# A change to a kernel

A Trainium2 kernel in raw Bass. Each change is traced through the code before it is run; then its result is given, and at the end why.

## The inputs

From the reference program:

~~~python
D_MODEL = 1024
BATCH = 1
SEQ = 256
DEPTH = 2
D_FF = 2816
DN_HEADS = 4
DN_HEAD_DIM = 128
DN_KEY_DIM = DN_HEADS * DN_HEAD_DIM
DN_VAL_DIM = DN_HEADS * DN_HEAD_DIM
DN_CONV = 4
DN_CHUNK = 64
CV_CHANNELS = 512
CV_KERNEL = 31
MLA_HEADS = 4
MLA_Q_LORA = 384
MLA_KV_LORA = 256
MLA_NOPE = 128
MLA_ROPE = 64
MLA_V = 128
ATTN_BLOCK = 128
ROPE_THETA = 10000.0
N_BRANCHES = 3
DEEPNORM_ALPHA = (2 * DEPTH) ** 0.25
DEEPNORM_BETA = (8 * DEPTH) ** -0.25
NORM_EPS = 1e-5
IN_SIZES = (DN_KEY_DIM, DN_KEY_DIM, DN_VAL_DIM, DN_VAL_DIM, DN_HEADS, DN_HEADS,
            2 * CV_CHANNELS, MLA_Q_LORA, MLA_KV_LORA, MLA_ROPE, N_BRANCHES * D_MODEL)
D_IN = sum(IN_SIZES)
N_MIXERS = 2
CONV_WIDTH = 3
ATTN_GROUPS = ((128, 1), (512, 4), (2048, 16))
N_GROUPS = len(ATTN_GROUPS)
HEADS_PER_GROUP = 5
HEAD_DIM = 64
ATTN_WIDTH = N_GROUPS * HEADS_PER_GROUP * HEAD_DIM
N_EXPERTS = 8
TOP_K = 2
D_FF_EXPERT = 2816
RMS_EPS = 1e-6
N_EVEN = (DEPTH + 1) // 2
N_ODD = DEPTH // 2
def setup_inputs(seed=0):
    out = dict(first_inputs(seed))
    for name, value in second_inputs(seed + 1).items():
        if name != "x":
            out[name + "_2"] = value
    return out
def setup_inputs(seed=0):
    import zlib
    import numpy as np
    out = dict(_drawn_inputs(seed))
    spreads = {}
    factors = {'b_gate': 8.0,
     'dn_a_log': 2.888,
     'dn_norm_w': 18.223,
     'cv_glu_b': 7.794,
     'cv_dw_b': 6.033,
     'cv_ln_g': 8.0,
     'cv_ln_b': 8.0,
     'cv_b_pw2': 4.579,
     'mla_q_norm_w': 8.0,
     'mla_kv_norm_w': 8.0}
    for name, (base, spread) in spreads.items():
        noise = np.random.default_rng([zlib.crc32(name.encode()), seed]).standard_normal(out[name].shape)
        drawn = base * np.exp(spread * noise) if base else spread * noise
        out[name] = jnp.asarray(drawn.astype(out[name].dtype))
    for name, factor in factors.items():
        out[name] = (out[name] * factor).astype(out[name].dtype)
    return out
~~~

## The kernel

This version passes the check below. Parts that the changes do not touch are left out, as marked.

~~~python
from contextlib import ExitStack
import numpy as np
import concourse.bass as bass
from concourse import mybir
F32 = mybir.dt.float32
F32R = mybir.dt.float32r
I32 = mybir.dt.int32
ALU = mybir.AluOpType
ACT = mybir.ActivationFunctionType
AX = mybir.AxisListType
P = 128
SEQ, D, DEPTH = 256, 1024, 2
TT = SEQ // P
KD = D // P
FF, FSTEP = 2816, 256
NS = FF // FSTEP
FB = FSTEP // P
HEADS, HD, CHUNK = 4, 128, 64
CV, TAPS = 512, 31
CB = CV // P
QL, KVL, NOPE, ROPE, VD = 384, 256, 128, 64, 128
# ... lines 22 to 24 left out
LN_EPS, RMS_EPS, L2_EPS = 1e-5, 1e-6, 1e-6
# ... lines 26 to 40 left out
FFN_LAYER = 2 * NS
MIX_USES = 20
LN_LAYER = 3
ROW_GATE, ROW_CONV, ROW_GLU, ROW_DWB, ROW_LNG, ROW_LNB, ROW_PW, ROW_QN, ROW_KVN, ROWS = (
# ... lines 45 to 72 left out
COLUMN_USES, ROW_USES = (1, 2, 3, 4, 8, 9, 10, 11, 12, 13), (5, 6)
BRANCH_USES, OUT_USES = (14, 16, 17), (18, 19)
SPLIT_USES = sorted(COLUMN_USES + ROW_USES + BRANCH_USES + OUT_USES)
# ... lines 76 to 78 left out
OUT_PARTS = 10
SECOND_COLUMNS, SECOND_ROWS = (1, 2, 3, 4, 5), (9, 10, 11, 12, 13)
SECOND_SPLITS = SECOND_COLUMNS + SECOND_ROWS
# ... lines 82 to 107 left out
PANEL_WORDS = max(sum(-(-rows // P) * cols for _, rows, cols in [(m, r, c) for m, _, r, _, c in pieces])
# ... lines 109 to 116 left out
def build(nc, a, out):
    with ExitStack() as ctx:
# ... lines 119 to 122 left out
        def v3(tile, at, *dims):
            n = int(np.prod(dims))
            piece = tile[:, at:at + n]
            if len(dims) == 1:
                return piece
            names = "abcd"[:len(dims)]
            return piece.rearrange(f"p ({' '.join(names)}) -> p {' '.join(names)}", **dict(zip(names, dims)))
        weights_at = -(-nc.sbuf_base // 32) * 32
        gate_w = sb("gate_w", [P, KD, FSTEP])
        up_w = sb("up_w", [P, KD, FSTEP])
        down_w = sb("down_w", [P, FB, D])
# ... lines 134 to 147 left out
        pcol = sb("pcol", [P, ROWS])
# ... lines 149 to 173 left out
        panel_rest = [nc.alloc_sbuf_tensor_at(f"panel_rest{i}", [P, PANEL_WORDS], F32R, offset=panel_at[i]) for i in range(2)]
# ... lines 175 to 179 left out
        banks = ctx.enter_context(nc.psum_tensor("banks", [P, 8, 512], F32))
        acc = banks[:, 0:4, :].rearrange("p (t n) c -> p t (n c)", t=TT)
        act_t = v3(ffn_tmp, FB * SEQ, FB, SEQ)
        mod_w = v3(mod_unit, 0, KD, MOD_COLS)
        def parts(at, step, *dims):
            return [v3(ffn_arena, at + j * step, *dims) for j in range(2)]
# ... lines 186 to 191 stand in the diff
            return (cols // P, D) if name[0] == "d" else (KD, cols)
        def expert_tile(name, rest=False):
            dims = expert_shape(name)
            if name == "d5":
                return v3(mod_rest if rest else mod_sum, 1024, *dims)
# ... lines 197 to 207 left out
        inv_t = v3(arena, 7168, TT, HEADS, P)
        v_beta = v3(arena, 8192, TT, HEADS, HD)
# ... lines 210 to 222 left out
        k_dec = v3(arena, 15408, TT, HEADS, HD)
        oT_parts = [v3(ffn_arena, at, HEADS, SEQ) for at in (15408, 2048)]
        qk_sq = v3(arena, 16432, 4, HEADS, HD)
        u_tok = v3(arena, 16432, TT, HEADS, HD)
        wT = v3(arena, 17456, TT, HEADS, P)
        states = [v3(arena, 18480, HEADS, HD), v3(arena, 13360, HEADS, HD)]
# ... lines 229 to 234 left out
        cvT = v3(mod_unit, 1024, CB, SEQ)
        cv_parts = parts(2048, 1024, CB, SEQ)
# ... lines 237 to 243 left out
        q_rot = v3(arena, 9472, TT, HEADS, ROPE)
        qrT = v3(arena, 9984, 2, SEQ)
        k_rot = v3(arena, 10496, TT, 2, ROPE)
        krT = v3(arena, 10752, SEQ)
# ... lines 248 to 251 left out
        moT_parts = [v3(ffn_arena, at, HEADS, SEQ) for at in (15104, 6144)]
# ... lines 253 to 309 left out
        gate_in, up_in, down_in, mod_in = sem("gate_in"), sem("up_in"), sem("down_in"), sem("mod_in")
        gate_done, up_done, down_done = sem("gate_done"), sem("up_done"), sem("down_done")
        gate_high, up_high, down_high = sem("gate_high"), sem("up_high"), sem("down_high")
        gate_low, up_low, down_low = sem("gate_low"), sem("up_low"), sem("down_low")
# ... lines 314 to 335 left out
        join_done, uw_done, uw_copied = sem("join_done"), sem("uw_done"), sem("uw_copied")
        read_done, v_new_ready, o_done, o_copied = sem("read_done"), sem("v_new_ready"), sem("o_done"), sem("o_copied")
        write_done, state_ready = sem("write_done"), sem("state_ready")
        o_var, o_std, o_ready, o_turned = sem("o_var"), sem("o_std"), sem("o_ready"), sem("o_turned")
        out_high, out_low = sem("out_high"), sem("out_low")
# ... lines 341 to 343 left out
        y_done, y_merged = sem("y_done"), sem("y_merged")
        lora_var, lora_std, lora_norm, lora_turned, lora_ready = (
            sem("lora_var"), sem("lora_std"), sem("lora_norm"), sem("lora_turned"), sem("lora_ready"))
        up_pair, up_taken, qv_done, v_taken, q_rotated = sem("up_pair"), sem("up_taken"), sem("qv_done"), sem("v_taken"), sem("q_rotated")
        rot_turned, rot_ready = sem("rot_turned"), sem("rot_ready")
        score_done, max_ready, exp_ready, prob_ready = sem("score_done"), sem("max_ready"), sem("exp_ready"), sem("prob_ready")
        probT_done, probT_ready, mo_done = sem("probT_done"), sem("probT_ready"), sem("mo_done")
# ... lines 351 to 370 left out
        def expert_done(i, name, before=False):
            return i * E_LOADS + load_number(name) + 1 - (E_LOADS if before else 0)
        def expert_half(i, name, h, before=False):
# ... lines 374 to 616 left out
        def _(pool):
# ... lines 618 to 654 left out
            for l in range(DEPTH):
                pool.wait_ge(z_taken, l + 1)
# ... lines 657 to 667 stand in the diff
            for g in range(AG):
# ... lines 669 to 671 left out
        mm = nc.tensor.matmul
        def turn(out, tile):
            k = tile.shape[0]
            return nc.tensor.transpose(out, tile, ident[0:k, 0:k])
# ... lines 676 to 685 left out
        def ffn_gate(pe, n, s, ffn_in=ffn_in):
            pe.wait_ge(gate_low, n + s + 2)
            pe.wait_ge(silu_done, n + s + 1)
            ffn_in(4, gate_parts).then_inc(gate_done, 1)
# ... lines 690 to 693 left out
        def down_block(units, weights, f, t, start, stop):
            for c in range(2):
# ... lines 696 to 704 stand in the diff
                    for f in range(FB):
                        last = down_block(units, weights, f, t, False, s == NS - 1 and f == FB - 1)
                    if t == TT - 1:
                        last.then_inc(down_done, 1)
                    elif s == NS - 1:
                        last.then_inc(tile_done, 1)
        def ffn_down(pe, n, s, first=False, final=False, units=unit_parts, weights=down_parts, width=SEQ):
            pe.wait_ge(down_low, n + s + 2)
            pe.wait_ge(act_ready, n + s + 1)
            for f in range(FB):
# ... lines 715 to 721 stand in the diff
            ffn_gate(pe, n, 1)
            ffn_up(pe, n, 1)
            ffn_down(pe, n, 0, first=True)
            with pe.Fori(2, NS - 1) as s:
                ffn_gate(pe, n, s)
                ffn_up(pe, n, s)
# ... lines 728 to 734 stand in the diff
                for t in range(TT):
# ... lines 736 to 740 left out
        def expert_in_pe(pe, i, name, bank, skipped=0, first=False):
# ... lines 742 to 750 left out
        def expert_gate_pe(pe, i, s, step, first=False):
# ... lines 752 to 845 left out
        act_fn = nc.scalar.activation
        def panel_high(act, n, s, landed_, done, tile, weights, high):
            act.wait_ge(landed_, (n + s) * 16 + 16)
            act.wait_ge(done, n + s + 1)
            for half in halves(tile):
                act_fn(weights[0][:, half, :], tile[:, half, :], ACT.Copy).then_inc(high, 1)
# ... lines 852 to 872 left out
        def silu_act(act, n, s, width):
# ... lines 874 to 884 stand in the diff
                    down_act(act, n, s)
                act.wait_ge(unit_ready, n + s + 2)
                act_fn((last_unit_parts if final else unit_parts)[0], act_t, ACT.Copy).then_inc(unit_high, 1)
            up_act(act, n, 0)
            with act.Fori(0, NS - 1) as s:
                step(s)
            step(NS - 1, True)
        def expert_high_act(act, i, name, skipped=0, which=(0, 1)):
            loads, own = slot_loads(name)
            extra = 1 if E_SLOT[name] in (E_SLOT["g0"], E_SLOT["u0"]) else 0
            tile, high = expert_tile(name), expert_high(name)
            at = E_ORDER.index(name) - 3
            whole = E_ORDER[at] in E_NARROW and name not in E_NARROW
            for h in which:
# ... lines 899 to 902 left out
                act_fn(high[:, half, :], tile[:, half, :], ACT.Copy).then_inc(expert_hi, 1 if h else 1 + skipped)
        def expert_silu_act(act, i, s, step, width):
            act.wait_ge(expert_used, expert_half(i, f"g{s}", 1))
            act.wait_ge(unit_ready, step + 1)
            act_fn(ffn_tmp[:, 0:width], banks[:, 4, 0:width], ACT.Silu).then_inc(silu_done, 1)
# ... lines 908 to 912 left out
        def expert_act(act, i, weigh_act, gathered_act, slots_act, last=False):
# ... lines 914 to 944 left out
        def std_act(act, m, eps, tiles=range(TT)):
            for t in tiles:
                act.wait_ge(var_ready, m * TT - TT + t + 1)
                act_fn(spread[:, t, 0:1], moments[:, t, 1:2], ACT.Sqrt, bias=eps).then_inc(std_ready, 1)
# ... lines 949 to 965 left out
        def panel_low(dve, n, s, high, tile, weights, low):
            for i, half in enumerate(halves(tile)):
                dve.wait_ge(high, (n + s) * 2 + i + 1)
                last = tt(weights[1][:, half, :], tile[:, half, :], weights[0][:, half, :].bitcast(F32), ALU.subtract)
            last.then_inc(low, 1)
        def gate_vec(dve, n, s):
            panel_low(dve, n, s, gate_high, gate_w, gate_parts, gate_low)
# ... lines 973 to 976 left out
        def x_low_vec(dve, f, x=x_parts, width=SEQ):
            for i, half in enumerate(halves(HT)):
                dve.wait_ge(x_high, f * 2 + i + 1)
                tt(x[1][:, half, :], HT[:, half, 0:width], x[0][:, half, :].bitcast(F32), ALU.subtract).then_inc(x_low, 1)
        def turned_vec(dve, f):
            dve.wait_ge(x_high, f * 2 + 1)
            tt(x_parts[1][:, :, 0:P], turned_tile(0), x_parts[0][:, :, 0:P].bitcast(F32), ALU.subtract).then_inc(x_low, 1)
            dve.wait_ge(x_half, f + 1)
            tt(x_parts[1][:, 0:4, P:], turned_tile(1)[:, 0:4, :], x_parts[0][:, 0:4, P:].bitcast(F32), ALU.subtract)
            dve.wait_ge(x_high, f * 2 + 2)
            tt(x_parts[1][:, 4:8, P:], turned_tile(1)[:, 4:8, :], x_parts[0][:, 4:8, P:].bitcast(F32), ALU.subtract).then_inc(x_low, 1)
        def unit_vec(dve, n, s, width):
# ... lines 989 to 995 stand in the diff
                if m is not None and not final:
                    mod_vec(dve, m, s + 1, bass.ds(s * MOD_COLS + MOD_COLS, MOD_COLS))
                elif m is not None:
                    mod_vec(dve, m, NS, slice(NS * MOD_COLS, 3 * D))
# ... lines 1000 to 1006 stand in the diff
                    down_vec(dve, n, s)
                units = last_unit_parts if final else unit_parts
                dve.wait_ge(unit_high, n + s + 1)
                tt(units[1], act_t, units[0].bitcast(F32), ALU.subtract).then_inc(act_ready, 1)
            up_vec(dve, n, 0)
            if m is not None:
                mod_vec(dve, m, 0, slice(0, MOD_COLS))
            gate_vec(dve, n, 1)
            unit_vec(dve, n, 0, FB * SEQ)
            up_vec(dve, n, 1)
            if m is not None:
                mod_vec(dve, m, 1, slice(MOD_COLS, 2 * MOD_COLS))
            down_vec(dve, n, 0)
            dve.wait_ge(unit_high, n + 1)
            tt(unit_parts[1], act_t, unit_parts[0].bitcast(F32), ALU.subtract).then_inc(act_ready, 1)
            with dve.Fori(1, NS - 1) as s:
                step(s)
            step(NS - 1, True)
        def expert_low_vec(dve, i, name, skipped=0, which=(0, 1)):
            tile, rest, high = expert_tile(name), expert_tile(name, True), expert_high(name)
            for h in which:
                half = halves(tile)[h]
                dve.wait_ge(expert_hi, (E_AT + expert_done(i, name)) * 2 - 1 + h)
                tt(rest[:, half, :], tile[:, half, :], high[:, half, :].bitcast(F32), ALU.subtract).then_inc(expert_lo, 1 if h else 1 + skipped)
# ... lines 1031 to 1039 left out
        def expert_vec(dve, i, last=False):
# ... lines 1041 to 1096 left out
        def mixer_pe(pe, l):
# ... lines 1098 to 1104 left out
            def half_ready(q):
                pe.wait_ge(half_low, l * MIX_HALVES + q + 1)
                return mix_half(q)[:0:-1]
# ... lines 1108 to 1249 left out
            for t in range(TT):
                for b in range(CB):
                    last = turn(banks[:, 4 + t, b * P:(b + 1) * P], cv_acc[:, b, t * P:(t + 1) * P])
            last.then_inc(cv_turned, 1)
# ... lines 1254 to 1260 stand in the diff
            last.then_inc(uw_done, 1)
# ... lines 1262 to 1266 left out
            def out_half(bank, use, src, j, half):
                weights = half_ready(2 * SPLIT_USES.index(use) + j // 2)
                b = 2 * (j % 2) + half
                for k in range(4):
                    last = split_mm(banks[:, bank + j, half * SEQ:(half + 1) * SEQ], [w[:, k, b * P:(b + 1) * P] for w in weights],
                                    [v[:, k, :] for v in src], k == 0, k == 3)
                return last
# ... lines 1274 to 1300 stand in the diff
                for h in range(HEADS):
                    if c:
# ... lines 1303 to 1309 stand in the diff
                bank = (0, 0, 1, 2, 2)[b]
                at = (0, SEQ, 0, 0, SEQ)[b]
                for t in range(TT):
                    last = turn(banks[:, bank, at + t * P:at + (t + 1) * P], lora[:, t, b * P:(b + 1) * P])
# ... lines 1314 to 1331 left out
            for j in range(4):
                pe.wait_ge(y_merged, l * 12 + j + 1)
                src, w, kb = (cqT, uq_h, QB) if j < 2 else (ckvT, ukv_h, KVB)
                for half in range(2):
                    h = 2 * (j % 2) + half
                    for k in range(kb):
# ... lines 1338 to 1357 stand in the diff
                if t == 0:
                    return banks[:, 4 + 3 * (h % 2), (h // 2) * P:(h // 2 + 1) * P]
                return banks[:, 5 + h % 2, (h // 2) * SEQ:(h // 2 + 1) * SEQ]
            for two in range(2):
# ... lines 1362 to 1369 left out
            pe.wait_ge(out_low, l * OUT_PARTS + 4)
# ... lines 1371 to 1374 left out
            for h in range(HEADS):
                for i in range(3):
                    src = first_s[:, h, :] if i == 0 else second_s[:, h, (i - 1) * P:i * P]
                    last = turn(banks[:, 4 + (h * 3 + i) // 4, ((h * 3 + i) % 4) * P:((h * 3 + i) % 4 + 1) * P], src)
            last.then_inc(probT_done, 1)
# ... lines 1380 to 1392 stand in the diff
                    for k in range(4):
                        if t == 0 and k % 2 == 0:
                            half_ready(2 * SPLIT_USES.index(18 + i) + k // 2)
                            pe.wait_ge(out_low, l * OUT_PARTS + 6 + (4 * i + k) // 2 + 1)
                        weights = mix_half(2 * SPLIT_USES.index(18 + i) + k // 2)[:0:-1]
# ... lines 1398 to 1402 left out
        def param_act(act, l):
# ... lines 1404 to 1406 left out
            act_fn(dwcol[:, 0:TAPS * CB], banks[:, 5, P:P + TAPS * CB], ACT.Copy).then_inc(param_ready, 1)
        def mixer_act(act, l):
            def copy(out, src):
                return act_fn(out, src, ACT.Copy)
            def flat(ap):
                return ap.rearrange("p a b -> p (a b)")
            def high(q):
# ... lines 1414 to 1416 left out
                else:
                    act.wait_ge(panel_in_second[use % 2], l * SECOND_LAYER[use % 2] + 16 * (sum(u % 2 == use % 2 for u in SPLIT_USES[:q // 2]) + 1))
                if 11 <= q < 15:
                    act.wait_ge(half_used, l * 4 + q - 10)
                elif 27 <= q < 30:
                    act.wait_ge(y_done, l * 12 + 2 * (q - 26))
# ... lines 1423 to 1429 stand in the diff
                copy(dst, raw_).then_inc(half_high, 1)
            def gate_pair(i):
                act.wait_ge(pair_done, l * 22 + (i if i < 19 else 22))
                for half in range(2):
                    b = 2 * (i - 11) + half
                    dst = HT[:, b - KD, :] if KD <= b < 2 * KD else gates[:, b, :]
                    last = act_fn(dst, banks[:, 4 + i % 4, half * SEQ:(half + 1) * SEQ], ACT.Sigmoid,
                                  bias=pcol[:, ROW_GATE + b:ROW_GATE + b + 1])
                last.then_inc(pair_taken, 1)
            act.drain()
            copy(x_parts[0], HT[:]).then_inc(half_high, 1)
# ... lines 1441 to 1445 left out
            for i in range(6):
                act.wait_ge(pair_done, l * 22 + i + 1)
                copy(raw[:, 2 * i:2 * i + 2, 4:260], banks[:, 4 + i % 4, :].rearrange("p (a b) -> p a b", a=2)).then_inc(pair_taken, 1)
# ... lines 1449 to 1451 left out
            for i in range(6, 10):
                act.wait_ge(pair_done, l * 22 + i + 1)
                for half in range(2):
                    b = 2 * (i - 6) + half
                    dst = glu_a[:, b, :] if b < CB else glu_s[:, b - CB, :]
                    last = act_fn(dst, banks[:, 4 + i % 4, half * SEQ:(half + 1) * SEQ], ACT.Identity if b < CB else ACT.Sigmoid,
                                  bias=pcol[:, ROW_GLU + b:ROW_GLU + b + 1])
# ... lines 1459 to 1530 left out
            for i in range(5):
                for t in range(TT):
# ... lines 1533 to 1535 left out
                    copy(turn_b[:, t, :, :].rearrange("p h c -> p (h c)"), banks[:, t, :]).then_inc(turn_copied, 1)
# ... lines 1537 to 1541 left out
                    gate_pair(18 + i)
            act.wait_ge(lora_var, l + 1)
# ... lines 1544 to 1566 stand in the diff
                dst = cqT[:, b, :] if b < QB else ckvT[:, b - QB, :]
                last = act_fn(dst, banks[:, bank, at:at + SEQ], ACT.Identity, scale=pcol[:, ROW_QN + b:ROW_QN + b + 1], bias=0.0)
            last.then_inc(lora_ready, 1)
            act.wait_ge(o_var, l + 1)
            act_fn(o_scale, o_sum, ACT.Sqrt, scale=1.0 / HD, bias=LN_EPS).then_inc(o_std, 1)
# ... lines 1572 to 1574 left out
            for t in range(TT):
                last = copy(v_tok[:, t, :], banks[:, t, :])
            last.then_inc(v_taken, 1)
            for j in range(4):
# ... lines 1579 to 1590 stand in the diff
                for i, tile in enumerate((first_s, second_s)):
                    c = 4 * i + h
                    last = act_fn(tile[:, h, :], tile[:, h, :], ACT.Exp, scale=MLA_SCALE, bias=s_max[:, c:c + 1], accum_out=s_sum[:, c:c + 1])
            act.drain().then_inc(exp_ready, 1)
            high(29)
            act.wait_ge(probT_done, l + 1)
# ... lines 1597 to 1605 stand in the diff
                act.wait_ge(y_merged, l * 12 + 8 + j + 1)
                copy(merged_parts[0][:, 2 * j:2 * j + 2, :], merged[:, 2 * j:2 * j + 2, :]).then_inc(out_high, 1)
            high(32)
            high(33)
        def mixer_vec(dve, l):
# ... lines 1611 to 1614 left out
            def low(first, last):
                for q in range(first, last):
                    raw_, rest, high = mix_half(q)
                    dve.wait_ge(half_high, l * MIX_SPLITS + q + 2)
                    tt(rest, raw_, high.bitcast(F32), ALU.subtract).then_inc(half_low, 1)
            dve.wait_ge(half_high, l * MIX_SPLITS + 1)
            tt(x_parts[1], HT[:], x_parts[0].bitcast(F32), ALU.subtract).then_inc(mix_low, 1)
# ... lines 1622 to 1663 left out
            def taps(first, last):
                for j in range(first, last):
                    dve.drain()
                    for b in range(CB):
                        w = dwcol[:, CB * j + b:CB * j + b + 1]
                        src = glu_pad[:, b, 2 + j:2 + j + SEQ]
                        if j == 0:
                            ts(cv_acc[:, b, :], src, w, pcol[:, ROW_DWB + b:ROW_DWB + b + 1], ALU.mult, ALU.add)
                        else:
                            stt(cv_acc[:, b, :], src, w, cv_acc[:, b, :], ALU.mult, ALU.add)
# ... lines 1674 to 1682 stand in the diff
            dve.drain()
# ... lines 1684 to 1753 left out
            tt(inv8, one(ident[:]).to_broadcast([P, TT * HEADS, P]), inv8, ALU.subtract).then_inc(inv_start, 1)
# ... lines 1755 to 1770 left out
            for i in range(5):
# ... lines 1772 to 1774 left out
                for t in range(TT):
                    dve.wait_ge(join_done, l * 10 + 2 * i + t + 1)
                    if i < 4:
                        f = inv[:, t, :, :].rearrange("p h c -> p (h c)")
# ... lines 1779 to 1788 stand in the diff
            dve.wait_ge(cv_turned, l + 1)
# ... lines 1790 to 1807 left out
            low(24, 25)
# ... lines 1809 to 1814 stand in the diff
                    b = 2 * j + half
                    last = stt(merged[:, b, :], banks[:, 4 + j, half * SEQ:(half + 1) * SEQ], pcol[:, ROW_PW + b:ROW_PW + b + 1],
                               HT[:, b, :], ALU.add, ALU.mult)
                last.then_inc(y_merged, 1)
            for c in range(4):
                t, r = c // 2, slice((c % 2) * CHUNK, (c % 2 + 1) * CHUNK)
                if c:
# ... lines 1822 to 1845 stand in the diff
            sq8 = square.rearrange("p t (h c) -> p (t h) c", h=HEADS)
# ... lines 1847 to 1859 left out
            def merge(j, first_y, first_gate, bank):
                dve.wait_ge(y_done, l * 12 + first_y + j + 1)
# ... lines 1862 to 1864 left out
                tt(m, m, branch, ALU.add).then_inc(y_merged, 1)
# ... lines 1866 to 1884 left out
            dve.drain().then_inc(q_rotated, 1)
            low(27, 28)
            for i in range(2):
                two = slice(2 * i, 2 * i + 2)
# ... lines 1889 to 1911 left out
            low(29, 30)
# ... lines 1913 to 1919 stand in the diff
            merge(0, 8, 2 * KD, 4)
# ... lines 1921 to 1936 left out
        def _(pe):
# ... lines 1938 to 1944 left out
            turn(banks[:, 3, 160:164], small[0:2 * TT, 192:192 + P]).then_inc(setup_turned, 1)
            for l in range(DEPTH):
                n = l * FFN_LAYER
                turn_h(pe, l * 6, mod=l * 2 - 1 if l else None)
                ffn_pe(pe, n, l * 2)
                pe.wait_ge(const_ready, 2)
# ... lines 1951 to 1957 stand in the diff
                for t in range(TT):
# ... lines 1959 to 1989 left out
            for use in SECOND_COLUMNS:
                for j in range(2):
# ... lines 1992 to 1994 left out
                    weights = second_half_ready(2 * SECOND_SPLITS.index(use) + j)
# ... lines 1996 to 2117 left out
        def _(act):
# ... lines 2119 to 2124 left out
            for l in range(DEPTH):
# ... lines 2126 to 2131 left out
                ffn_act(act, n)
                std_act(act, l * LN_LAYER + 1, 4 * LN_EPS, [0])
                ht_act(act, l * 12 + 4, 0)
                param_act(act, l)
# ... lines 2136 to 2151 stand in the diff
                        act.wait_ge(norm_done, 2 * NORMS + t + 1)
# ... lines 2153 to 2156 left out
                    act_fn(spread[:, t, 0:1], moments[:, t, 1:2], ACT.Sqrt, scale=1.0 / D, bias=RMS_EPS).then_inc(std_ready, 1)
# ... lines 2158 to 2162 left out
            def norm_act(j):
                for q in (0, 2):
                    act.wait_ge(turned, 4 * (NORMS + j) + q + 1)
                    for half in range(2):
                        b = 2 * q + half
                        last = act_fn(HT[:, b, :], banks[:, 4 + q, half * SEQ:(half + 1) * SEQ], ACT.Identity,
                                      scale=mod_scale[:, b:b + 1], bias=mod_col[:, 24 * j + b:24 * j + b + 1])
                    last.then_inc(ht_ready, 1)
                grow_act(j)
            def norm_high_act(j):
                for q in range(4):
# ... lines 2174 to 2176 left out
                    for half in range(2):
                        b = 2 * q + half
                        last = act_fn(x_parts[0][:, b, :], banks[:, 4 + q, half * SEQ:(half + 1) * SEQ], ACT.Identity,
                                      scale=mod_scale[:, b:b + 1], bias=mod_col[:, 24 * j + b:24 * j + b + 1])
# ... lines 2181 to 2186 left out
            def second_high(q):
# ... lines 2188 to 2192 left out
                first = 2 * len(SECOND_COLUMNS)
# ... lines 2194 to 2259 left out
            def gathered_blocks(blocks):
                for b in blocks:
                    last = act_fn(HT[:, b, 0:P], banks[:, 6 + b // 4, (b % 4) * P:(b % 4 + 1) * P], ACT.Identity,
                                  scale=mod_scale[:, b:b + 1], bias=mod_col[:, 72 + b:73 + b])
# ... lines 2264 to 2294 left out
        def _(dve):
# ... lines 2296 to 2311 left out
            for l in range(DEPTH):
                n = l * FFN_LAYER
                if l == 0:
                    gate_vec(dve, n, 0)
                turned_vec(dve, l * 2)
                if l:
                    dve.wait_ge(mod_col_done, l * 2)
# ... lines 2319 to 2327 stand in the diff
            def norm_tile(j, t):
# ... lines 2329 to 2353 left out
            def second_low(first, last):
                for q in range(first, last):
                    raw_, rest, high = second_half(q)
                    dve.wait_ge(half_high, DEPTH * MIX_SPLITS + q + (2 if q < 2 * len(SECOND_COLUMNS) else 3))
                    tt(rest, raw_, high.bitcast(F32), ALU.subtract).then_inc(half_low, 1)
# ... lines 2359 to 2376 left out
            for i in range(4):
                two = slice(2 * i, 2 * i + 2)
# ... lines 2379 to 2644 left out
~~~

## The check

Each version is built for the chip and then run in the instruction-level simulator with its race detector on. The run must end, and the outputs must be finite and agree with the reference within bounds. A version can fail by a data race, a semaphore race, a deadlock, NaN or inf, wrong values, a read of memory that it has not written, or a refusal by the build. The simulator fills memory that was never written with NaN and refuses most reads of bytes that still belong to an earlier tile.

## Change 1, to the kernel above

~~~diff
--- before.py
+++ after.py
@@ -186,6 +186,7 @@
         gate_parts, up_parts, down_parts = parts(6144, 2048, KD, FSTEP), parts(10240, 2048, KD, FSTEP), parts(14336, 2048, FB, D)
         x_parts, unit_parts = parts(2048, 2048, KD, SEQ), parts(0, 512, FB, SEQ)
         last_down_parts, last_unit_parts = parts(6144, 2048, FB, D), parts(10240, 512, FB, SEQ)
+        LAST_DOWN = [[v3(t, 0, FB, D) for t in panel_rest], last_down_parts]
         slot_x_parts, slot_unit_parts = parts(18432, 1024, KD, P), parts(20480, 512, E_WIDTH // P, P)
         def expert_shape(name):
             cols = expert_cols(int(name[1]))
@@ -657,11 +658,6 @@
                 z = z_tok.rearrange("p t (h v) -> p (t h) v", h=HEADS)
                 nc.gpsimd.tensor_tensor(z, z, norm_row[:].rearrange("p (o v) -> p o v", o=1).to_broadcast([P, TT * HEADS, HD]),
                                         ALU.mult).then_inc(z_scaled, 1)
-                for first in (l * FFN_LAYER + NS, l * FFN_LAYER + FFN_LAYER)[:2 if l + 1 < DEPTH else 1]:
-                    for i, half in enumerate((slice(0, KD // 2), slice(KD // 2, KD))):
-                        pool.wait_ge(gate_high, first * 2 + i + 1)
-                        last = nc.gpsimd.tensor_tensor(gate_parts[1][:, half, :], gate_w[:, half, :], gate_parts[0][:, half, :].bitcast(F32), ALU.subtract)
-                    last.then_inc(gate_low, 1)
             pool.wait_ge(angle_ready, 1)
             nc.gpsimd.memset(band[:, 0, :, :], 0.0)
             keep(band[:, 0, 1, :], ALU.is_ge, [[1, P]], 0, -1, MASKED)
@@ -696,9 +692,9 @@
                 last = split_mm(banks[:, 2 * t + c, :], [u[:, f, t * P:(t + 1) * P] for u in units],
                                 [w[:, f, c * 512:(c + 1) * 512] for w in weights], start, stop)
             return last
-        def ffn_down_last(pe, n):
-            for t in range(TT):
-                for s, units, weights in ((NS - 2, unit_parts, down_parts), (NS - 1, last_unit_parts, last_down_parts)):
+        def ffn_down_last(pe, n, last_down):
+            for t in range(TT):
+                for s, units, weights in ((NS - 2, unit_parts, down_parts), (NS - 1, last_unit_parts, last_down)):
                     if t == 0:
                         pe.wait_ge(down_low, n + s + 2)
                         pe.wait_ge(act_ready, n + s + 1)
@@ -715,7 +711,7 @@
                 for t in range(width // P):
                     last = down_block(units, weights, f, t, first and f == 0, final and f == FB - 1)
             last.then_inc(down_done, 1)
-        def ffn_pe(pe, n, f):
+        def ffn_pe(pe, n, f, last_down=last_down_parts):
             pe.wait_ge(x_low, f * 2 + 2)
             ffn_gate(pe, n, 0)
             ffn_up(pe, n, 0)
@@ -728,7 +724,7 @@
                 ffn_down(pe, n, s - 1)
             ffn_gate(pe, n, NS - 1)
             ffn_up(pe, n, NS - 1)
-            ffn_down_last(pe, n)
+            ffn_down_last(pe, n, last_down)
         def gather_pe(pe, i, in_halves=False):
             pe.wait_ge(pick_ready, i + 1)
             for b in range(KD):
@@ -874,11 +870,11 @@
             act.wait_ge(gate_done, n + s + 2)
             act.wait_ge(unit_ready, n + s + 1)
             act_fn(ffn_tmp[:, 0:width], banks[:, 4, 0:width], ACT.Silu).then_inc(silu_done, 1)
-        def ffn_act(act, n):
+        def ffn_act(act, n, last_down=last_down_parts):
             def step(s, final=False):
                 silu_act(act, n, s, FB * SEQ)
                 if final:
-                    panel_high(act, n, s, down_in, gate_done, down_w, last_down_parts, down_high)
+                    panel_high(act, n, s, down_in, gate_done, down_w, last_down, down_high)
                 else:
                     gate_act(act, n, s + 1)
                     up_act(act, n, s + 1)
@@ -989,7 +985,7 @@
             dve.wait_ge(silu_done, n + s + 2)
             dve.wait_ge(up_done, n + s + 2)
             tt(v3(ffn_tmp, FB * SEQ, width), ffn_tmp[:, 0:width], banks[:, 5, 0:width], ALU.mult).then_inc(unit_ready, 1)
-        def ffn_vec(dve, n, m=None):
+        def ffn_vec(dve, n, m=None, last_down=last_down_parts):
             def step(s, final=False):
                 if not final:
                     gate_vec(dve, n, s + 1)
@@ -1000,7 +996,7 @@
                     dve.drain().then_inc(mod_summed, 1)
                 dve.drain()
                 if final:
-                    panel_low(dve, n, s, down_high, down_w, last_down_parts, down_low)
+                    panel_low(dve, n, s, down_high, down_w, last_down, down_low)
                 unit_vec(dve, n, s, FB * SEQ)
                 if not final:
                     up_vec(dve, n, s + 1)
@@ -1254,7 +1250,8 @@
             pe.wait_ge(step_done, l * 10 + 10)
             for t in range(TT):
                 for h in range(HEADS):
-                    mm(banks[:, t, h * HD:(h + 1) * HD], inv_t[:, t, h, :], v_beta[:, t, h, :], start=True, stop=True)
+                    last = mm(banks[:, t, h * HD:(h + 1) * HD], inv_t[:, t, h, :], v_beta[:, t, h, :], start=True, stop=True)
+            last.then_inc(uw_done, 1)
             for t in range(TT):
                 for h in range(HEADS):
                     last = mm(banks[:, 2 + t, h * P:(h + 1) * P], k_beta[:, t, h, :], inv_t[:, t, h, :], start=True, stop=True)
@@ -1274,27 +1271,28 @@
             def out_pair(bank, use, src, j):
                 out_half(bank, use, src, j, 0)
                 out_half(bank, use, src, j, 1).then_inc(y_done, 1)
-            pe.wait_ge(uw_copied, l + 1)
             for c in range(4):
                 t, r = c // 2, slice((c % 2) * CHUNK, (c % 2 + 1) * CHUNK)
                 state = states[(c + 1) % 2]
+                if c < 2:
+                    pe.wait_ge(uw_copied, l * 2 + c + 1)
                 if c:
                     pe.wait_ge(state_ready, l * 3 + c)
                     for h in range(HEADS):
                         last = mm(banks[:, 0, h * HD:(h + 1) * HD], wT[:, t, h, :], state[:, h, :], start=True, stop=True)
                     last.then_inc(read_done, 1)
-                    if c == 1:
+                    if c == 2:
                         pe.wait_ge(out_low, l * OUT_PARTS + 2)
-                    last = out_half(4, 14, cv_parts, (c - 1) // 2, (c - 1) % 2)
-                    if c == 2:
-                        last.then_inc(y_done, 1)
+                        out_half(4, 14, cv_parts, 0, 0)
+                    elif c == 3:
+                        out_half(4, 14, cv_parts, 0, 1).then_inc(y_done, 1)
                     pe.wait_ge(v_new_ready, l * 3 + c)
                     if c > 1:
                         pe.wait_ge(o_copied, l * 4 + c)
                 src = v_new if c else u_tok
                 if c < 3:
                     for h in range(HEADS):
-                        last = mm(banks[:, 2, h * HD:(h + 1) * HD], k_dec[r, t, h, :], src[r, t, h, :], start=True, stop=True)
+                        last = mm(banks[:, 2 if c else 5, h * HD:(h + 1) * HD], k_dec[r, t, h, :], src[r, t, h, :], start=True, stop=True)
                     last.then_inc(write_done, 1)
                 if c == 1:
                     pe.wait_ge(o_copied, l * 4 + c)
@@ -1303,7 +1301,7 @@
                         mm(banks[:, 1, h * HD:(h + 1) * HD], e_row[:, t, h, :], state[:, h, :], start=True, stop=False)
                     last = mm(banks[:, 1, h * HD:(h + 1) * HD], qk[:, t, h, :], src[:, t, h, :], start=not c, stop=True)
                 last.then_inc(o_done, 1)
-            out_half(4, 14, cv_parts, 1, 1).then_inc(y_done, 1)
+            out_pair(4, 14, cv_parts, 1)
             pe.wait_ge(lora_norm, l + 1)
             pe.wait_ge(o_copied, l * 4 + 4)
             for b in range(QB + KVB):
@@ -1338,20 +1336,21 @@
                         last = mm(banks[:, 4 + j, half * SEQ:(half + 1) * SEQ], w[:, k, h, 0:NOPE], src[:, k, :],
                                   start=k == 0, stop=k == kb - 1)
                 last.then_inc(up_pair, 1)
+                if j == 1:
+                    pe.wait_ge(q_rotated, l + 1)
+                    for i in range(2):
+                        for t in range(TT):
+                            turn(banks[:, 2, i * SEQ + t * P:i * SEQ + (t + 1) * P],
+                                 q_rot[:, t, 2 * i:2 * i + 2, :].rearrange("p h c -> p (h c)"))
+                    for t in range(TT):
+                        last = turn(banks[:, 3, t * P:(t + 1) * P], k_rot[:, t, :, :].rearrange("p h c -> p (h c)"))
+                    last.then_inc(rot_turned, 1)
             pe.wait_ge(v_taken, l + 1)
             pe.wait_ge(o_ready, l + 1)
             for h in range(HEADS):
                 for t in range(TT):
                     last = turn(banks[:, h // 2, (h % 2) * SEQ + t * P:(h % 2) * SEQ + (t + 1) * P], o_tok[:, t, h, :])
             last.then_inc(o_turned, 1)
-            pe.wait_ge(q_rotated, l + 1)
-            for j in range(2):
-                for t in range(TT):
-                    turn(banks[:, 2, j * SEQ + t * P:j * SEQ + (t + 1) * P],
-                         q_rot[:, t, 2 * j:2 * j + 2, :].rearrange("p h c -> p (h c)"))
-            for t in range(TT):
-                last = turn(banks[:, 3, t * P:(t + 1) * P], k_rot[:, t, :, :].rearrange("p h c -> p (h c)"))
-            last.then_inc(rot_turned, 1)
             pe.wait_ge(up_taken, l * 4 + 4)
             pe.wait_ge(rot_ready, l + 1)
             def score_bank(h, t):
@@ -1380,13 +1379,24 @@
             out_half(0, 16, oT_parts, 3, 1).then_inc(y_done, 1)
             pe.wait_ge(probT_ready, l + 1)
             for h in range(HEADS):
-                dst = banks[:, 4 + h // 2, (h % 2) * SEQ:(h % 2 + 1) * SEQ]
+                if h == 0:
+                    pe.wait_ge(y_merged, l * 12 + 6)
+                dst = banks[:, h // 2, (h % 2) * SEQ:(h % 2 + 1) * SEQ]
                 mm(dst[:, 0:P], v_tok[:, 0, h * VD:(h + 1) * VD], probT[:, h, 0, :], start=True, stop=True)
                 for kt in range(TT):
                     last = mm(dst[:, P:], v_tok[:, kt, h * VD:(h + 1) * VD], probT[:, h, 1 + kt, :], start=kt == 0, stop=kt == TT - 1)
-            last.then_inc(mo_done, 1)
+                if h % 2:
+                    last.then_inc(mo_done, 1)
+            high, rest = half_ready(2 * SPLIT_USES.index(17))
+            pe.wait_ge(out_high, l * OUT_PARTS + 6)
+            for k in range(4):
+                mm(banks[:, 4, 0:SEQ], high[:, k, 0:P], moT_parts[0][:, k, :], start=k == 0, stop=False)
+                mm(banks[:, 4, 0:SEQ], rest[:, k, 0:P], moT_parts[0][:, k, :], start=False, stop=False)
             pe.wait_ge(out_low, l * OUT_PARTS + 6)
-            for j in range(4):
+            for k in range(4):
+                mm(banks[:, 4, 0:SEQ], high[:, k, 0:P], moT_parts[1][:, k, :], start=False, stop=k == 3)
+            out_half(4, 17, moT_parts, 0, 1).then_inc(y_done, 1)
+            for j in range(1, 4):
                 out_pair(4, 17, moT_parts, j)
             for i in range(2):
                 for t in range(TT):
@@ -1423,7 +1433,7 @@
                 elif q >= 32:
                     act.wait_ge(y_done, l * 12 + 12)
                 elif q >= 30:
-                    act.wait_ge(mo_done, l + 1)
+                    act.wait_ge(mo_done, l * 2 + 2)
                 elif q > 2:
                     act.wait_ge(pair_done, l * 22 + (q if q < 11 else q - 4))
                 raw_, _, dst = mix_half(q)
@@ -1544,23 +1554,29 @@
             act_fn(lora_scale, lora_ms, ACT.Sqrt, bias=LN_EPS).then_inc(lora_std, 1)
             act.wait_ge(cv_var, l + 1)
             act_fn(cv_scale, cv_mom[:, :, 1], ACT.Sqrt, bias=LN_EPS).then_inc(cv_std, 1)
-            act.wait_ge(uw_done, l + 1)
-            for t in range(TT):
-                copy(u_tok[:, t, :, :].rearrange("p h c -> p (h c)"), banks[:, t, :])
+            act.wait_ge(uw_done, l * 2 + 1)
+            for t in range(TT):
+                last = copy(u_tok[:, t, :, :].rearrange("p h c -> p (h c)"), banks[:, t, :])
+            last.then_inc(uw_copied, 1)
+            act.wait_ge(uw_done, l * 2 + 2)
             for t in range(TT):
                 last = copy(wT[:, t, :, :].rearrange("p h c -> p (h c)"), banks[:, 2 + t, :])
             last.then_inc(uw_copied, 1)
             act.wait_ge(cv_back, l + 1)
-            for i in range(2):
-                for dst in (cvT, cv_parts[0]):
-                    for b in (2 * i, 2 * i + 1):
-                        last = act_fn(dst[:, b, :], banks[:, 6 + i, (b % 2) * SEQ:(b % 2 + 1) * SEQ], ACT.Silu,
-                                      scale=pcol[:, ROW_LNG + b:ROW_LNG + b + 1], bias=pcol[:, ROW_LNB + b:ROW_LNB + b + 1])
-                last.then_inc(out_high, 1)
+            def cv_silu(dst, i):
+                for b in (2 * i, 2 * i + 1):
+                    last = act_fn(dst[:, b, :], banks[:, 6 + i, (b % 2) * SEQ:(b % 2 + 1) * SEQ], ACT.Silu,
+                                  scale=pcol[:, ROW_LNG + b:ROW_LNG + b + 1], bias=pcol[:, ROW_LNB + b:ROW_LNB + b + 1])
+                return last
+            cv_silu(cvT, 0)
             for c in range(4):
                 r = slice((c % 2) * CHUNK, (c % 2 + 1) * CHUNK)
                 act.wait_ge(o_done, l * 4 + c + 1)
                 copy(o_tok[r, c // 2, :, :].rearrange("p h c -> p (h c)"), banks[r, 1, :]).then_inc(o_copied, 1)
+                if c == 0:
+                    cv_silu(cv_parts[0], 0).then_inc(out_high, 1)
+                    cv_silu(cvT, 1)
+                    cv_silu(cv_parts[0], 1).then_inc(out_high, 1)
             act.wait_ge(lora_turned, l + 1)
             for b in range(QB + KVB):
                 bank, at = (0, 0, 1, 2, 2)[b], (0, SEQ, 0, 0, SEQ)[b]
@@ -1579,12 +1595,13 @@
                 act.wait_ge(up_pair, l * 4 + j + 1)
                 dst = qnT if j < 2 else knT
                 copy(flat(dst[:, 2 * (j % 2):2 * (j % 2) + 2, :]), banks[:, 4 + j, :]).then_inc(up_taken, 1)
+                if j == 1:
+                    act.wait_ge(rot_turned, l + 1)
+                    copy(flat(qrT), banks[:, 2, :])
+                    copy(krT, banks[:, 3, 0:SEQ]).then_inc(rot_ready, 1)
             act.wait_ge(o_turned, l + 1)
             for i in range(2):
                 copy(flat(oT_parts[0][:, 2 * i:2 * i + 2, :]), banks[:, i, :]).then_inc(out_high, 1)
-            act.wait_ge(rot_turned, l + 1)
-            copy(flat(qrT), banks[:, 2, :])
-            copy(krT, banks[:, 3, 0:SEQ]).then_inc(rot_ready, 1)
             high(28)
             act.wait_ge(max_ready, l + 1)
             for h in range(HEADS):
@@ -1597,9 +1614,9 @@
             for i in range(3):
                 last = copy(probT.rearrange("p h i c -> p (h i c)")[:, i * 512:(i + 1) * 512], banks[:, 4 + i, :])
             last.then_inc(probT_ready, 1)
-            act.wait_ge(mo_done, l + 1)
             for i in range(2):
-                copy(flat(moT_parts[0][:, 2 * i:2 * i + 2, :]), banks[:, 4 + i, :]).then_inc(out_high, 1)
+                act.wait_ge(mo_done, l * 2 + i + 1)
+                copy(flat(moT_parts[0][:, 2 * i:2 * i + 2, :]), banks[:, i, :]).then_inc(out_high, 1)
             high(30)
             high(31)
             for j in range(4):
@@ -1674,9 +1691,9 @@
             low(10, 11)
             taps(0, 3)
             low(11, 12)
-            taps(3, 12)
+            taps(3, 11)
             low(12, 14)
-            taps(12, 13)
+            taps(11, 13)
             dve.wait_ge(lora_taken, l + 1)
             for t in range(TT):
                 tt(soft_x[:, 4 * t:4 * t + 4], logits[:, t, 0:HEADS], head_rows[:, HEADS:], ALU.add)
@@ -1779,10 +1796,10 @@
                         tt(f, f, banks[:, 2 + t, :], ALU.subtract)
                     f = inv_t[:, t, :, :].rearrange("p h c -> p (h c)")
                     tt(f, f, banks[:, t, :], ALU.subtract).then_inc(step_done, 1)
-                if i == 1:
+                if i == 0:
                     low(23, 24)
                 if i < 4:
-                    taps((22, 26, 29, 30)[i], (26, 29, 30, TAPS)[i])
+                    taps((22, 25, 29, 30)[i], (25, 29, 30, TAPS)[i])
                     done = dve.drain()
                     if i == 3:
                         done.then_inc(cv_conv, 1)
@@ -1809,6 +1826,9 @@
             def out_low_vec(n, dst, src, high_):
                 dve.wait_ge(out_high, l * OUT_PARTS + n)
                 tt(dst, src, high_.bitcast(F32), ALU.subtract).then_inc(out_low, 1)
+            def cv_low(i):
+                two = slice(2 * i, 2 * i + 2)
+                out_low_vec(i + 1, cv_parts[1][:, two, :], cvT[:, two, :], cv_parts[0][:, two, :])
             def cv_merge(j):
                 dve.wait_ge(y_done, l * 12 + j + 1)
                 for half in range(2):
@@ -1822,24 +1842,23 @@
                     dve.wait_ge(read_done, l * 3 + c)
                     tt(v_new[r, t, :, :].rearrange("p h c -> p (h c)"), u_tok[r, t, :, :].rearrange("p h c -> p (h c)"),
                        banks[r, 0, :], ALU.subtract).then_inc(v_new_ready, 1)
+                    if c == 1:
+                        cv_low(0)
                 if c < 3:
                     dve.wait_ge(write_done, l * 3 + c + 1)
                     if c == 0:
-                        nc.vector.tensor_copy(states[0].rearrange("p h c -> p (h c)"), banks[:, 2, :]).then_inc(state_ready, 1)
+                        nc.vector.tensor_copy(states[0].rearrange("p h c -> p (h c)"), banks[:, 5, :]).then_inc(state_ready, 1)
                     else:
                         for h in range(HEADS):
                             last = stt(states[c % 2][:, h, :], states[(c + 1) % 2][:, h, :], chunk_e[:, 4 * c + h:4 * c + h + 1], banks[:, 2, h * HD:(h + 1) * HD],
                                        ALU.mult, ALU.add)
                         last.then_inc(state_ready, 1)
                     dve.drain()
-                if c == 0:
-                    for i in range(2):
-                        two = slice(2 * i, 2 * i + 2)
-                        out_low_vec(i + 1, cv_parts[1][:, two, :], cvT[:, two, :], cv_parts[0][:, two, :])
-                elif c == 1:
+                if c == 1:
+                    cv_low(1)
+                elif c == 2:
                     low(25, 26)
-                elif c == 2:
-                    cv_merge(0)
+            cv_merge(0)
             cv_merge(1)
             dve.wait_ge(o_copied, l * 4 + 4)
             o8 = o_tok.rearrange("p t h c -> p (t h) c")
@@ -1913,7 +1932,7 @@
             merge(3, 4, 0, 0)
             for i in range(2):
                 two = slice(2 * i, 2 * i + 2)
-                out_low_vec(5 + i, moT_parts[1][:, two, :], banks[:, 4 + i, :].rearrange("p (h s) -> p h s", h=2), moT_parts[0][:, two, :])
+                out_low_vec(5 + i, moT_parts[1][:, two, :], banks[:, i, :].rearrange("p (h s) -> p h s", h=2), moT_parts[0][:, two, :])
             def merged_low(j):
                 two = slice(2 * j, 2 * j + 2)
                 out_low_vec(7 + j, merged_parts[1][:, two, :], merged[:, two, :], merged_parts[0][:, two, :])
@@ -1951,7 +1970,7 @@
                 mixer_pe(pe, l)
                 turn_h(pe, l * 6 + 4, fill=4)
                 spin(0, 1)
-                ffn_pe(pe, n + NS, l * 2 + 1)
+                ffn_pe(pe, n + NS, l * 2 + 1, LAST_DOWN[l])
             pe.wait_ge(norm_done, DEPTH * 6 + 1)
             mod_pe(pe, 2 * DEPTH - 1, banks[:, 0, 0:24]).then_inc(mod_col_done, 1)
             def norm_pe(j):
@@ -2136,16 +2155,13 @@
                 std_act(act, l * LN_LAYER + 1, 4 * LN_EPS, [1])
                 ht_act(act, l * 12 + 4, 1)
                 mixer_act(act, l)
-                std_act(act, l * LN_LAYER + 2, LN_EPS, [0])
                 gate_act(act, n + NS, 0)
-                std_act(act, l * LN_LAYER + 2, LN_EPS, [1])
+                std_act(act, l * LN_LAYER + 2, LN_EPS)
                 turned_act(act, l * 12 + 8)
-                ffn_act(act, n + NS)
-                std_act(act, l * LN_LAYER + 3, 4 * LN_EPS, [0])
+                ffn_act(act, n + NS, LAST_DOWN[l])
                 if l + 1 < DEPTH:
-                    act.wait_ge(down_done, n + 2 * NS + 1)
                     gate_act(act, n + FFN_LAYER, 0)
-                std_act(act, l * LN_LAYER + 3, 4 * LN_EPS, [1])
+                std_act(act, l * LN_LAYER + 3, 4 * LN_EPS)
             def rms_act(j, tiles=range(TT)):
                 for t in tiles:
                     if j == 0:
@@ -2319,9 +2335,12 @@
                 ffn_vec(dve, n, l * 2)
                 layer_norm(dve, l * LN_LAYER + 1, 2 * ALPHA, (down_done, n + NS + 1))
                 mixer_vec(dve, l)
+                gate_vec(dve, n + NS, 0)
                 layer_norm(dve, l * LN_LAYER + 2, ALPHA, (mix_done, l + 1))
                 turned_vec(dve, l * 2 + 1)
-                ffn_vec(dve, n + NS, l * 2 + 1)
+                ffn_vec(dve, n + NS, l * 2 + 1, LAST_DOWN[l])
+                if l + 1 < DEPTH:
+                    gate_vec(dve, n + FFN_LAYER, 0)
                 if l == DEPTH - 1:
                     norm_start(0)
                 layer_norm(dve, l * LN_LAYER + 3, 2 * ALPHA, (down_done, n + 2 * NS + 1))
~~~

### Trace

1. The hunks in order.
 - `LAST_DOWN` views both `panel_rest` tiles as [FB, D] for layer 0; layer 1 keeps `last_down_parts`.
 - Pool loses its two `gate_low` blocks.
 - `ffn_down_last`, `ffn_pe`, `ffn_act` and `ffn_vec` take `last_down`.
 - PE: `uw_done` twice per layer; `uw_copied` waited at c=0 and c=1; conv halves move to c=2 and c=3; the c=0 write product goes to bank 5; rotation transposes move behind up pair j=1; the MLA output goes to banks 0 and 1 with `mo_done` twice; the first product of use 17 is split by hand in bank 4.
 - ACT: the matching waits, `cv_silu` reordered, rotation copies earlier.
 - DVE: taps and `low(23, 24)` shift; `cv_low`, `low(25, 26)` and `cv_merge(0)` move; the moT subtraction reads banks 0 and 1; `gate_vec` is called for both seams.
 - ACT's norm and gate order changes at the seams.

2. Does `LAST_DOWN[0]` fit? FB*D = 2*1024 = 2048 words. A mixer half is read as `w[:, k, b*P:(b+1)*P]` with k to 3 and b to 3, so 4*512 = 2048 words, and panels are stored in such tiles. dtype is F32R, as for the other parts. ACT writes index 0 through `panel_high`, DVE writes index 1 through `panel_low`, and PE waits `down_low` at n+s+2 before reading. All three engines receive `LAST_DOWN[l]`. The next visible use of the rest panels is the layer 1 mixer, behind layer 0's last matmuls. What else lies at `panel_at` is left out.

3. Is `gate_parts` free when ACT converts the gate of n+22? The removed wait was `down_done` n+23, needed while `last_down_parts` sat at 6144. In layer 0 the last down panel is elsewhere, and `last_unit_parts` is at 10240, beyond 6144..10240. `panel_high` still waits `gate_done` at count n+23. Since `silu_act` waits n+s+2 for step s, step 21 gives n+23, so the last gate matmuls are over. Closed by that wait.

4. Are the `gate_low` counts whole? Pool's increments covered gates n+11 and, in layer 0, n+22. DVE now calls `gate_vec(dve, n + NS, 0)` before `layer_norm` 2 and `gate_vec(dve, n + FFN_LAYER, 0)` under `l + 1 < DEPTH`. Same two per layer 0, one for layer 1. ACT calls `gate_act` before `std_act`, so DVE's wait on `gate_high` needs nothing from the later norm. The old split, std then gate, would have blocked; both std calls now follow. No cycle.

5. What did the removed Pool block order? For l=1 it held Pool until `gate_high` 67 and 68, after mixer 1. Pool now reaches `pool.wait_ge(angle_ready, 1)` and the band memset once `z_scaled` is done. If band overlays mixer memory and `angle_ready` comes early, this races. The address of band and the producer of `angle_ready` are in left-out lines; no finding can be drawn.

6. Delta rule, c=0, l=0. PE writes banks 0 and 1, `uw_done`=1; ACT copies them to `u_tok`, `uw_copied`=1. PE writes wT to banks 2 and 3, `uw_done`=2. At c=0 PE waits `uw_copied` 1, then writes bank 5 and bank 1; bank 1 has been copied, and ACT may be reading 2 and 3. Is bank 5 still read? It held the conv transposes (4+t). The ACT Silu reads banks 6 and 7 after `cv_back`; the few PE lines between `uw_done` and `out_half` are left out and stand where those back-transposes belong, ahead of c=0, and they need DVE's normalised result. DVE copies bank 5 on `write_done` 1. At c=1 PE waits `uw_copied` 2 before bank 2 and wT. Layer 1: counts 3 and 4 against l*2+1 and l*2+2. Agree.

7. Bank 5 again: pair 1 of use 14 writes it after the loop, after `state_ready` 1. Good.

8. Conv order. ACT: cvT pair 0, o copy c=0, parts 0 (`out_high` 1), cvT 1, parts 1 (`out_high` 2). DVE at c=1: `v_new`, `cv_low(0)`, state, `cv_low(1)`, giving `out_low` 2. PE at c=1 needs only `v_new_ready` 1 and `o_copied` 1, then at c=2 `state_ready` 2 and `out_low` 2. DVE's `cv_low(1)` needs only ACT's work after `o_done` 1. c=3 raises `y_done` 1, the pair after it 2; `cv_merge(0)` and `cv_merge(1)` follow DVE's last `v_new`. No wait turns back on itself. Half 24 (index of 14 is 12) is lowered before; half 25 serves j=2 and 3, after the loop.

9. Rotations. PE waits `q_rotated` after j=1. DVE raises it before `low(27, 28)` and the oT subtraction, and no printed DVE wait ahead of it asks for pairs 2 or 3. Banks 2 and 3 against pairs in 4..7: disjoint. ACT waits `rot_turned` after taking pair 1, and PE raises that before pair 2. qrT is 9984..10496, krT 10752..11008, q_rot ends at 9984, k_rot 10496..10752: no overlap with their sources. Whether ckvT or o_tok lies there is left out; it is a real new lifetime overlap to keep in mind.

10. MLA output. Old content of banks 0 and 1 is the use-16 product, merged as y_merged 5 and 6; PE waits 6. h=1 and h=3 raise `mo_done` 2l+1 and 2l+2. ACT copies bank i at 2l+i+1; DVE subtracts at `out_high` 5+i. ACT on bank 1 and DVE on bank 0 may overlap, different banks, which the Trainium skill's PSUM page allows; on the same bank DVE follows ACT's increment. moT_parts[0] 15104..16128 overlaps oT_parts[0] 15408..16432, but the oT matmuls were issued earlier on PE, and matmuls complete in program order (the Trainium skill, TensorE page). `high(30)` waits the second count.

11. Hand split in bank 4. `half_ready` returns `[:0:-1]` of (raw, rest, high), so (high, rest). start is at k=0 of the first loop only, stop at k=3 of the last; the products are high*high, rest*high, high*low. Columns 0:256 close before half 1 starts with its own clear in columns 256:512, so clearing bits costs nothing. Bank 4's probT transposes were copied before `probT_ready`. Later output banks 0..3 come after `out_low` 6 and the merged waits. Closed.

12. Taps: 0-3, 3-11, 11-13, and 22-25, 25-29, 29-30, 30-31: contiguous. `low(23, 24)` at i=0 follows both `step_done` increments, so ACT and PE can reach their i=1 work. `gate_pair(19)` waits 22 pairs, and any high(23) must already precede that.

13. Forecast: no printed line yields a fault. The riskiest new access visible is the c=0 product into bank 5, closed by the conv chain ahead of it and `state_ready`. The residual doubt is a data race through hidden addresses (band, qrT, `panel_rest`).

Verdict before the run: it passes the check (chance of passing: 70 in 100).

### Result

The version passed the check.

## Why change 1 passed

A near version failed with a data race:

~~~text
PsumBankConflict: PSUM bank conflict (core 0): PE WRITE(banks) and the earlier Activation READ(banks) both use PSUM bank 2, partitions 0-31, and nothing orders them: the earlier instruction is Activation instruction #220 and engine PE is only synchronized with Activation instructions through #219.
Prior Instruction I-11243 : ACT Activation wait:S[uw_done]>=2 out=[dt.float32@arena_set+17456:[[21552, 128], [1, 512]]] in=[dt.float32@banks_set+1024:[[4096, 128], [1, 512]], 0, 1, 0] func=ActivationFunctionType.Copy 
[cut]
~~~

From that version to this one:

~~~diff
--- before.py
+++ after.py
@@ -1293,5 +1293,5 @@
                 if c < 3:
                     for h in range(HEADS):
-                        last = mm(banks[:, 2, h * HD:(h + 1) * HD], k_dec[r, t, h, :], src[r, t, h, :], start=True, stop=True)
+                        last = mm(banks[:, 2 if c else 5, h * HD:(h + 1) * HD], k_dec[r, t, h, :], src[r, t, h, :], start=True, stop=True)
                     last.then_inc(write_done, 1)
                 if c == 1:
@@ -1848,5 +1848,5 @@
                     dve.wait_ge(write_done, l * 3 + c + 1)
                     if c == 0:
-                        nc.vector.tensor_copy(states[0].rearrange("p h c -> p (h c)"), banks[:, 2, :]).then_inc(state_ready, 1)
+                        nc.vector.tensor_copy(states[0].rearrange("p h c -> p (h c)"), banks[:, 5, :]).then_inc(state_ready, 1)
                     else:
                         for h in range(HEADS):
~~~

The riskiest place is chunk c == 0. Its wait is now `uw_copied` at `l * 2 + c + 1`, which is 1 in layer 0. That count covers only ACT's `u_tok` copies from banks 0 and 1. ACT may still be copying `wT` from `banks[:, 2 + t, :]`, banks 2 and 3.

The c == 0 product therefore goes to `banks[:, 2 if c else 5, ...]`, and DVE reads it back from `banks[:, 5, :]`. Bank 2 is first rewritten at c == 1, after `uw_copied` 2, the increment on ACT's last `wT` copy. Bank 5 is next written by `out_pair(4, 14, cv_parts, 1)`, after `state_ready`, so DVE's copy is over.

The near version kept bank 2 for c == 0. Its message names that pair: ACT's copy waiting on `uw_done` >= 2 and reading bank 2 is Activation #220, while PE was synchronized only through #219. These two hunks are the only difference.

The deciding rule comes from the message: PE's write and ACT's read of one bank need an order. The Trainium skill's PSUM page says the same of two engines on one bank and quadrant, and calls it a hardware error on the chip. Bank 5's earlier conv readers finish in lines that are left out, so that part rests on the pass.

The trace in hindsight. The forecast was right. Step 6 decided it: it set ACT "may be reading 2 and 3" beside the bank 5 write and put bank 2 behind `uw_copied` 2.

Step 8 is false in "PE at c=1 needs only `v_new_ready` 1 and `o_copied` 1": in layer 0 PE also waits `uw_copied` 2 and `state_ready` 1. No cycle follows from either.

Step 6's place for the back-transposes and step 12's "any high(23) must already precede that" were guesses about left-out lines. Steps 2, 5 and 9 left hidden addresses open. The simulator run reported no race over `panel_rest`, band, ckvT or o_tok, which settles those doubts for the check only.

To carry over. When one completion count is split in two so that a consumer starts after the first half, list the PSUM banks that the second half still reads and check that nothing issued between the two waits reads or writes them.
